# A change to a kernel

A Trainium2 kernel in raw Bass. Each change is traced through the code before it is run; then its result is given, and at the end why.

## The inputs

From the reference program:

~~~python
D_MODEL = 1024
BATCH = 1
SEQ = 256
DEPTH = 2
GRID_W = 64
CTX_LEN = 256
HEAD_DIM = 64
MIX_WIDTH = D_MODEL
N_MIX_HEADS = MIX_WIDTH // HEAD_DIM
N_DIR = 2
RET_HEADS = N_MIX_HEADS // 4
RET_WIDTH = RET_HEADS * HEAD_DIM
RET_CHUNK = 128
GDN_HEADS = N_MIX_HEADS // 4
GDN_WIDTH = GDN_HEADS * HEAD_DIM
GDN_CHUNK = 64
GDN_CONV = 5
SWA_HEADS = N_MIX_HEADS - RET_HEADS - GDN_HEADS
SWA_KV_HEADS = SWA_HEADS // 4
SWA_GROUP = SWA_HEADS // SWA_KV_HEADS
SWA_WIDTH = SWA_HEADS * HEAD_DIM
SWA_KV_WIDTH = SWA_KV_HEADS * HEAD_DIM
WINDOW = 128
ATTN_BLOCK = 128
ROPE_BASE = 10000.0
RET_COLS = 4 * RET_WIDTH
GDN_COLS = 4 * GDN_WIDTH + 2 * N_DIR * GDN_HEADS
SWA_COLS = SWA_WIDTH + 2 * SWA_KV_WIDTH
IN_COLS = RET_COLS + GDN_COLS + SWA_COLS
DENSE_FF = 2816
N_EXPERTS = 8
TOP_K = 2
EXPERT_FF = 3584
MOE_BLOCK = 128
N_DENSE_LAYERS = (DEPTH + 1) // 2
N_MOE_LAYERS = DEPTH // 2
EPS = 1e-6
kernel_name = 'hybrid_retention_deltanet_swa_moe_dit'
~~~

The reference program's inputs, by name, type and shape:

~~~text
x: float32 [1, 256, 1024]
c: float32 [1, 1024]
ctx: float32 [1, 256, 1024]
c_ctx: float32 [1024]
ada_w: float32 [2, 1024, 6144]
ada_b: float32 [2, 6144]
norm1_g: float32 [2, 1024]
w_in: float32 [2, 1024, 2832]
ret_decay: float32 [2, 2, 4]
ret_gn_g: float32 [2, 256]
gdn_conv_w: float32 [2, 5, 768]
gdn_a_log: float32 [2, 2, 4]
gdn_dt_bias: float32 [2, 2, 4]
gdn_norm_g: float32 [2, 64]
swa_sink: float32 [2, 8]
w_out: float32 [2, 1024, 1024]
norm2_g: float32 [2, 1024]
ffn_w1: float32 [1, 1024, 2816]
ffn_w3: float32 [1, 1024, 2816]
ffn_w2: float32 [1, 2816, 1024]
router_w: float32 [1, 1024, 8]
moe_w1: float32 [1, 8, 1024, 3584]
moe_w3: float32 [1, 8, 1024, 3584]
moe_w2: float32 [1, 8, 3584, 1024]
final_g: float32 [1024]
~~~

## The kernel

This version passes the check below. Parts that the changes do not touch are left out, as marked.

~~~python
from contextlib import ExitStack
import numpy as np
import concourse.bass as bass
from concourse import mybir
F32 = mybir.dt.float32
I32 = mybir.dt.int32
ALU = mybir.AluOpType
ACT = mybir.ActivationFunctionType
AX_X = mybir.AxisListType.X
P = 128
D = 1024
DT = D // P
# ... lines 13 to 58 left out
def const_table():
# ... lines 60 to 77 left out
    put("neg0", in_chunk(np.where(col >= row, 0.0, NEG)))
    put("neg1", in_chunk(np.where(col <= row, 0.0, NEG)))
# ... lines 80 to 84 left out
    kept = [(col // b == row // b) & np.where(row // b % 2 == 0, row >= col, row <= col) for b in LEVELS[1:]]
# ... lines 86 to 91 left out
    put("band", np.where(np.abs(i - j) <= 128, 0.0, NEG))
# ... lines 93 to 95 left out
    ang = np.where(f[:, None] < 16, (n // 64)[None, :], (n % 64)[None, :]).astype(np.float32) * inv[f % 16][:, None]
    put("cos", np.cos(ang))
    put("sin", np.sin(ang) * np.where(r % 64 < 32, -1.0, 1.0)[:, None])
# ... lines 99 to 120 left out
    def when(self, name, key):
        if self.known is None:
            return self.sem(name), 1
        return self.sem(name), self.known.at[name, key]
# ... lines 125 to 129 left out
def build(nc, A, out, ctab, known):
    ctx = ExitStack()
    with ctx:
        L = Ledger(nc, ctx, known)
        mark, when = L.mark, L.when
# ... lines 135 to 169 left out
        rqk, rv, sq, skd, sv, decay, smask, sc, pr, pt, krot, taps = carve(
            arena, (2048, 1024, 2048, 1024, 512, 2048, 3072, 1024, 1024, 1024, 512, 1024))
        oraw2, osq2, odev2 = ([x[:, i * 512:(i + 1) * 512] for i in range(2)] for x in (sc, pr, pt))
        rqk = rqk.rearrange("p (c n) -> p c n", c=4)
        rv = rv.rearrange("p (t n) -> p t n", t=TT)
        sq = sq.rearrange("p (c n) -> p c n", c=4)
# ... lines 176 to 180 left out
        gTB, gQ, gAA, gNT, gP1, gKD, gRW, gRU = zip(*(
            carve(arena, (2048, 1024, 2048, 1024, 1024, 1024, 1024, 1024)) for _ in range(2)))
# ... lines 183 to 247 left out
        def blocks(f):
            v = slot(where["up", f]).rearrange("p (h k w m n) -> p h k w m n", h=2, k=4, w=2, m=2)
# ... lines 250 to 254 left out
        def down_block(half, p):
            n = FF_PARTS[half][1] - FF_PARTS[half][0]
            v = slot(where["down", half, p])[:, 0:n * 2 * P].rearrange("p (k j i n) -> p k j i n", j=2, i=2, n=P)
# ... lines 258 to 266 left out
        def xblock(h, n):
            return hT[:, 4 * h:4 * h + 4, n * CTX:(n + 1) * CTX]
# ... lines 269 to 271 left out
        IN_PAIRS = [("gqk", 0), ("gqk", 1), ("gvz", 0), ("gvz", 1), ("sq", 0), ("sq", 1), ("rqk", 0), ("rqk", 1), ("rvg", 1)]
# ... lines 273 to 275 left out
        def in_blocks(i):
            name, q = IN_PAIRS[i]
            w = kslot(where[name, 0])
            return [[w[:, 4 * h:4 * h + 4, (2 * q + m) * P:(2 * q + m + 1) * P] for h in range(2)] for m in range(2)]
        def in_w(i, j):
            if j == 3:
                return in_blocks(i)[1][0]
# ... lines 283 to 286 left out
        def in_dst(i, m, n):
            name, q = IN_PAIRS[i]
# ... lines 289 to 291 left out
            to = zgate if name == "gvz" else rgate if name == "rvg" else sq if name == "sq" else rqk
            return to[:, c - 2 if i in (3, 8) else c, n * CTX:(n + 1) * CTX]
        def pair_done(eng, i):
            for name in ("q2", "q4", "q3"):
# ... lines 296 to 317 left out
            return spare[:, u % 2 * D:u % 2 * D + D]
        hg = hT[:, :, 0:P]
        sm_at = [0]
        def sml(n):
            sm_at[0] += n
            return small[:, sm_at[0] - n:sm_at[0]]
        ab = sml(64)
        spz, spe, spl = sml(32), sml(32), sml(32)
        gl = sml(32)
        beta = sml(32)
        gex = sml(128)
        gcs = sml(32)
        kdf = sml(32)
        bgf = sml(32)
        sdec_at = sm_at[0]
        sdec = sml(32)
        ssq = sml(32)
        mx, nmx, rsm, es, den = (sml(UNITS) for _ in range(5))
        lgt, lsum, l256, ln1, ealog = sml(8), sml(4), sml(8), sml(4), sml(8)
        sink8 = sml(8)
        root, rstd = sml(TT), sml(TT)
        hroot = sml(16).rearrange("p (t i q) -> p t i q", t=TT, i=2)
        assert sm_at[0] <= 616, sm_at
        router = sb("router", 64)[:, :].rearrange("p (k e) -> p k e", k=DT)
        rt = small[:, 0:352]
        rt_at = [0]
        def rts(n):
            rt_at[0] += n
            return rt[:, rt_at[0] - n:rt_at[0]]
        lgts = rts(16).rearrange("p (t e) -> p t e", t=2)
        sel = rts(16).rearrange("p (t e) -> p t e", t=2)
        wexp = rts(16).rearrange("p (t e) -> p t e", t=2)
        less, cmp1, cmp2 = (rts(64).rearrange("p (e f) -> p e f", e=8) for _ in range(3))
        rank, over, nm1, wsum, place, intf = rts(8), rts(8), rts(2), rts(2), rts(24), rts(12)
        nm4, third, third_at, n_spill = rts(4), rts(1), rts(SPILL), rts(1)
        itemf = small[:, 352:352 + 6 * (ITEMS + 1)]
        items = itemf.rearrange("p (i u) -> p i u", i=6)
        poolone = sb("poolone", 1)
        final_gain = xT[:, 0:4, 0:CTX]
        power = rt[:, 0:4].rearrange("p (t q) -> p t q", t=2)
        final_root, final_rstd = rt[:, 4:6], rt[:, 6:8]
        states = tmpB[:, 0:256].rearrange("p (d i n) -> p d i n", d=2, i=2)
        decayed = tmpB[:, 256:512].rearrange("p (d i n) -> p d i n", d=2, i=2)
        vnew = tmpA[:, 0:256]
        BOTH = [(t, d) for t in range(TT) for d in range(2)]
        def step_decay(n):
            at = [2 * (4 * d + t) * 2 + 2 * c for d, (t, c) in enumerate(steps(d)[n] for d in range(2))]
            apart = at[1] - at[0]
            x = small[:, sdec_at + at[0]:sdec_at + at[0] + 2 * apart].rearrange("p (d x) -> p d x", d=2)
            return x[:, :, 0:2].unsqueeze(3).broadcast_to([P, 2, 2, HD])
        VEC = [vecT[:, l * P:(l + 1) * P] for l in range(2)]
        modv = [m[:, :].rearrange("p (m v) -> p m v", v=2) for m in mods]
        condv = cond[:, :].rearrange("p (k n) -> p k n", k=DT)
        loads = []
        where = {}
        def load(key, s, pieces):
            loads.append((key, s, pieces))
            where[key] = s
        def wtile(ap, c0, n):
            return ap[:, c0:c0 + n].rearrange("(k p) n -> p k n", p=P)
        def kslot(s, n=512):
            return slot(s)[:, 0:DT * n].rearrange("p (k n) -> p k n", k=DT)
        def first_ada(s):
            return slot(s).rearrange("p (k n) -> p k n", k=4)
        def load_ada(l, n, s):
            load(("ada", l, n), s, [(kslot(s), wtile(A["ada_w"][l], n * 512, 512))])
        for l in range(2):
            if l == 0:
                for i in range(4):
                    m, h = divmod(i, 2)
                    load(("ada_first", m, h), 3 + i,
                         [(first_ada(3 + i), wtile(A["ada_w"][0], m * 1024, 1024)[:, 4 * h:4 * h + 4, :])])
            W = A["w_in"][l]
            for n, (name, c0) in enumerate((("gqk", 1024), ("gvz", 1536), ("kvab", None), ("sq", 2064),
# ... lines 392 to 398 stand in the diff
                load((name, l), at, pieces)
            if l == 0:
                for i, (la, n) in enumerate([(0, n) for n in range(4, 12)] + [(1, n) for n in range(12)]):
                    load_ada(la, n, i % 2)
            for n in range(2):
                load(("wo", l, n), n, [(kslot(n), wtile(A["w_out"][l], n * 512, 512))])
            if l == 0:
                s = 3
                for half, (f0, f1) in enumerate(FF_PARTS):
                    for f in range(f0, f1, 2):
                        v = kslot(s)
                        load(("up", f), s, [(v[:, :, 0:256], wtile(A["ffn_w1"][0], f * P, 256)),
                                            (v[:, :, 256:512], wtile(A["ffn_w3"][0], f * P, 256))])
                        s = 7 - s
                    n = f1 - f0
                    for p in range(DT // 2):
                        v = slot(s)[:, 0:n * 2 * P].rearrange("p (q n) -> p q n", q=n)
                        load(("down", half, p), s, [(v, A["ffn_w2"][0][f0 * P:f1 * P, p * 2 * P:(p + 1) * 2 * P].rearrange(
                            "(q p) n -> p q n", p=P))])
                        s = 7 - s
        phase_done = ctx.enter_context(nc.semaphore("phase_done"))
        AFTER_PHASE = {("up", 0): 2}
        SUMS_LEAVE = {("gqk", 1): "up_sums", ("gvz", 1): ("down_sums", 1), ("kvab", 1): ("down_sums", 0)}
        moe_used = ctx.enter_context(nc.semaphore("moe_used"))
        moe_slot_full = [ctx.enter_context(nc.semaphore(f"moe_slot_full{s}")) for s in range(HALVES)]
        (moe_sel_ready, moe_gathered, moe_rows_ready, moe_spread, moe_spread_ready, moe_silu_ready,
         moe_hid_ready, moe_turned, moe_hidT_ready, moe_y_ready, moe_scattered, moe_added, ints_ready,
         out_stored, moe_picks, rows_stored, index_picked, index_summed, index_ready, rows_fetched1, rows_fetched2) = [
             ctx.enter_context(nc.semaphore(n)) for n in (
             "moe_sel_ready", "moe_gathered", "moe_rows_ready", "moe_spread", "moe_spread_ready",
             "moe_silu_ready", "moe_hid_ready", "moe_turned", "moe_hidT_ready", "moe_y_ready",
             "moe_scattered", "moe_added", "ints_ready", "out_stored", "moe_picks",
             "rows_stored", "index_picked", "index_summed", "index_ready", "rows_fetched1", "rows_fetched2")]
        def parts(c):
            return range(4) if c < WCHUNKS - 1 else range(2)
        def joint(c):
            return c == WCHUNKS - 1
        def half(s):
            return ring[:, s * SLOT // 2:(s + 1) * SLOT // 2]
        def stream(chunks):
            order = []
            for i, c in enumerate(chunks):
                order += [("w13", c, b) for b in range(4)] if joint(c) else \
                    [("w1", c, b) for b in parts(c)] + [("w3", c, b) for b in parts(c)]
                if i:
                    order += [("w2", chunks[i - 1], b) for b in parts(chunks[i - 1])]
            return order + [("w2", chunks[-1], b) for b in parts(chunks[-1])]
        NPIECE = len(stream(WHOLE))
        assert NPIECE == 3 * HALVES
        def chunks_of(u):
            return PLAN[u][1] if type(u) is int else WHOLE
        def pieces_before(u):
            return sum(len(stream(c)) for _, c in PLAN[:u]) if type(u) is int else (u - 1) * NPIECE
        def chunks_before(u):
            return sum(len(c) for _, c in PLAN[:u]) if type(u) is int else (u - 1) * 4
        def column(u):
            return PLAN[u][0] if type(u) is int and u < STATIC else u - 1
        def moe_slot(u, n):
            return ((pieces_before(u) if type(u) is int else 0) + n + 4) % HALVES
        def landings(kind):
            return 32 if kind == "w13" else 16
        def landed(order, n, s):
            return sum(landings(k) for at, (k, c, b) in enumerate(order[:n + 1]) if moe_slot(0, at) == s)
        def slot_fills(u, n):
            s = moe_slot(u, n)
            if type(u) is int:
                before = [piece for _, c in PLAN[:u] for piece in stream(c)]
                return landed(before + stream(chunks_of(u)), len(before) + n, s)
            fixed = [piece for _, c in PLAN for piece in stream(c)]
            each = landed(stream(WHOLE), NPIECE - 1, s)
            return (u - 1) * each + (landed(fixed, len(fixed) - 1, s) - EXPERTS * each + landed(stream(WHOLE), n, s))
        def done_at(u, kind, c):
            kind = "w13" if joint(c) and kind != "w2" else kind
            return pieces_before(u) + max(n for n, (k, cc, b) in enumerate(stream(chunks_of(u))) if (k, cc) == (kind, c)) + 1
# ... lines 473 to 501 left out
        def weights(key):
            return when(f"slot_full{where[key]}", key)
# ... lines 504 to 515 left out
        def _(sp):
# ... lines 517 to 521 left out
            for key, s, pieces in loads:
                if key == ("sq", 0):
# ... lines 524 to 531 left out
                for i, (dst, src) in enumerate(pieces):
                    sp.dma_start(dst, src).then_inc(
                        *mark(f"slot_full{s}", key if i == len(pieces) - 1 else (key, i), 16))
                held[s] = key
            w1, w3, w2 = A["moe_w1"][0], A["moe_w3"][0], A["moe_w2"][0]
            def expert(u, e):
# ... lines 538 to 544 left out
                for n, (kind, c, b) in order:
                    s = moe_slot(u, n)
                    if first_item and n < HALVES:
                        if n == UNREAD[0]:
                            sp.wait_ge(*full(("u", 1, 3)))
                        elif n == 1:
# ... lines 551 to 591 left out
        def _(pe):
# ... lines 593 to 607 left out
            def ada_first():
# ... lines 609 to 615 left out
                for c in range(4):
                    ins = mm(psum[5][32 * c:32 * c + 32, :], condv[:, 4 * half + c, 6 - 2 * j:38 - 2 * j],
                             first_ada(where[piece])[:, c, i % 2 * 512:(i % 2 + 1) * 512], i == 0, i == 7)
# ... lines 619 to 621 left out
                elif i % 2:
                    ins.then_inc(*mark("ada_slot_used", piece))
                    L.note("released", piece, ("ada_slot_used", piece))
            def ada(count):
                for _ in range(count):
# ... lines 627 to 638 left out
                    for c in range(4):
                        k = 4 * half + c
                        ins = mm(psum[5][32 * c:32 * c + 32, :], condv[:, k, 6 - 2 * j:38 - 2 * j],
                                 kslot(where["ada", l, n])[:, k, :], (j, half) == (0, 0), (j, half) == (3, 1))
# ... lines 643 to 662 left out
                        ins = mm(o[GROUP * j:GROUP * (j + 1), 0:LAT], router_mod[:, k, :], xT[:, k, CTX:TOK],
                                 half == 0, half == 1)
                ins.then_inc(*filled("raw"))
            def logits():
                pe.wait_ge(*when("router_shift", 0))
                o = product("logits")
                mm(o[:, 16:24], const("ones"), shift_row)
                pe.wait_ge(*drained("raw"))
                for t in range(2):
                    ins = mm(o[:, 8 * t:8 * t + 8], raw_rows[:, t * P:(t + 1) * P], const("fold"))
                ins.then_inc(*filled("logits"))
            def norm(n, lo=0):
                if n == 3:
                    raw_logits()
                pe.wait_ge(*when("squares_added", (n, DT - 1)))
                o = product(("ss", n))
                for t in range(lo // P, TT):
                    ins = mm(o[:, t:t + 1], squares(n)[:, 0, t * P:(t + 1) * P], const("ones")[:, 0:1])
                ins.then_inc(*filled(("ss", n)))
                if n == 3:
                    logits()
                pe.wait_ge(*when("inverse_root", n))
                o = product(("rstd", n))
                for t in range(lo // P, TT):
                    ins = mm(o[:, t * P:(t + 1) * P], rstd[:, t:t + 1].to_broadcast([P, P]), ident)
                ins.then_inc(*filled(("rstd", n)))
            def by_channel(key, w, c, x, lo=0, ks=range(DT), banks=range(8)):
                o = product(key, banks)
                for k in ks:
                    ins = mm(o[:, lo:TOK], w[:, k, c * P:(c + 1) * P], x[:, k, lo:TOK], k == ks[0], k == ks[-1])
                ins.then_inc(*filled(key))
            def by_token(key, w, c0, n, t):
                o = product(key)
                for k in range(DT):
                    ins = mm(o[:, 0:n], hT[:, k, t * P:(t + 1) * P], w[:, k, c0:c0 + n], k == 0, k == DT - 1)
                ins.then_inc(*filled(key))
            late_at = [0]
            def late_half():
                i, half = divmod(late_at[0], 2)
                late_at[0] += 1
                key = (name, l, c) = LATE[i]
                source = ("gvz" if name == "z" else "rvg", l)
                if half == 0:
                    pe.wait_ge(*weights(source))
                    open_bank(pe, key, (5, 7)[i % 2])
                o, w = psum[L.at["bank", key]], kslot(where[source])
                for k in range(4 * half, 4 * half + 4):
                    if name == "rv":
                        ins = mm(o[:, 0:256], hT[:, k, c * P:(c + 1) * P], w[:, k, 0:256], k == 0, k == DT - 1)
                    else:
                        ins = mm(o[:, CTX:TOK], w[:, k, (2 + c) * P:(3 + c) * P], hT[:, k, CTX:TOK], k == 0, k == DT - 1)
                if half:
                    ins.then_inc(*filled(key))
                    if key == ("z", 1, 1) or i == len(LATE) - 1:
                        fill_frees(source, key)
            def in_product(name, i, a, x):
                o = product((name, i))
                for k in range(4):
                    ins = mm(o[:, 0:CTX], a[:, k, :], x[:, k, :], k == 0, k == 3)
                ins.then_inc(*filled((name, i)))
            def in_sum_product(name, i, j):
                pe.wait_ge(*when("wcomb", ("in", i, j)))
                if i == 0:
                    pe.wait_ge(*when("xcomb", ("in", j)))
                in_product(name, i, in_w(i, j), in_x(j))
            def in_rest(i):
                for name, j in (("q6", 2), ("q7", 3), ("q5", 1)):
                    in_sum_product(name, i, j)
                in_product("q4", i, in_blocks(i)[1][1], in_x(4))
                pe.wait_ge(*when("wcomb", ("in", i, 4)))
                in_product("q3", i, in_w(i, 4), xblock(1, 1))
            def in_pair(i):
                (a11, a12), _ = in_blocks(i)
                in_product("q1", i, a11, xblock(0, 0))
# ... lines 737 to 749 stand in the diff
                pe.wait_ge(*when("wcomb", ("in", 0, 4)))
                in_product("q3", 0, in_w(0, 4), xblock(1, 1))
                in_sum_product("q6", 0, 2)
                in_sum_product("q7", 0, 3)
                pe.wait_ge(*when("xcomb", ("in", 4)))
                in_product("q4", 0, in_blocks(0)[1][1], in_x(4))
                in_rest(1)
                fill_frees(("gqk", 0), ("q3", 1))
            def project_first():
                first_in_pairs()
                turn_vectors(1)
# ... lines 761 to 767 stand in the diff
                        for t in range(TT):
                            by_token(("vab", 0, t), w, P, 144, t)
                        fill_frees(("kvab", 0), ("vab", 0, TT - 1))
                    if q == 0 or name == "rvg":
                        pe.wait_ge(*weights((name, 0)))
                    in_pair(i)
                    if name == "rvg":
                        for t in range(TT):
                            by_token(("rv", 0, t), kslot(where[name, 0]), 0, 256, t)
                        fill_frees((name, 0), ("rv", 0, TT - 1))
                    elif q:
                        fill_frees((name, 0), ("q3", i))
            def project(l):
                if l == 0:
                    project_first()
                    return
                project_by_half()
                for name in ("kvab", "sq", "rqk"):
                    pe.wait_ge(*weights((name, l)))
                    w = kslot(where[name, l])
                    if name == "kvab":
                        keys = [(("sk", l), 0)]
                    else:
                        keys = [((name, l, c), c) for c in range(4)]
                    for key, c in keys:
                        keys_values = name == "kvab" or name == "rqk" and c >= 2
                        by_channel(key, w, c, hT, 0 if keys_values else CTX)
                    if name == "kvab":
                        for t in range(TT):
                            key = ("vab", l, t)
                            by_token(key, w, P, 144, t)
                    fill_frees((name, l), key)
            def window(l):
                pairs = window_pairs(l)
                banks = range(5) if l else range(6)
                def scores(j):
                    m, t = pairs[j]
                    nk = CTX if t < 2 else TOK
                    if j == 0:
                        pe.wait_ge(*drained(("sk", l)))
                        for c in range(4):
                            pe.wait_ge(*when("sq_ready", (l, c)))
                        pe.wait_ge(*when("sk_ready", l))
                    o = [product(("sc", l, j, p), banks) for p in range(2)]
                    for p in range(2):
                        hp = slice(p * HD, p * HD + HD)
                        mm(o[p][:, 0:nk], sq[hp, m, t * P:(t + 1) * P], skd[hp, m // 2, 0:nk])\
                            .then_inc(*filled(("sc", l, j, p)))
                def turn_probs(j):
                    for p in range(2):
                        pe.wait_ge(*when("probs", (l, j, p)))
                        o = product(("pt", l, j, p), banks)
                        for k in range(2 if pairs[j][1] < 2 else 4):
                            ins = turn(o[:, k * P:(k + 1) * P], prob(2 * j + p, 512)[:, k * P:(k + 1) * P])
                        ins.then_inc(*filled(("pt", l, j, p)))
                def values(j):
                    m, t = pairs[j]
                    key = so_key(l, m)
                    if t == pairs[0][1] and not (l and m % 2):
                        open_bank(pe, key, 6 if l else 6 + m % 2)
                    o = psum[L.at["bank", key]]
                    at = m % 2 * CTX + (t - 2) * P if l else t * P
                    nk = 2 if t < 2 else 4
                    for p in range(2):
                        pe.wait_ge(*drained(("pt", l, j, p)))
                    for k in range(nk):
                        for p in range(2):
                            ins = mm(o[p * HD:p * HD + HD, at:at + P],
                                     sv[:, k, (m // 2) * HD:(m // 2) * HD + HD],
                                     pT(j, p)[:, k * P:(k + 1) * P], k == 0, k == nk - 1)
                    if t == TT - 1 and (l == 0 or m % 2):
                        ins.then_inc(*filled(key))
                for j in range(len(pairs) + LAG + 1):
                    if j < len(pairs):
# ... lines 842 to 868 left out
            def retention_scores(l, i, part):
# ... lines 870 to 876 left out
                for j in range(2):
                    kt = j if part != 1 else 2 + j
                    for p in range(2):
                        hp = slice(p * HD, p * HD + HD)
                        ins = mm(o[p][:, j * 256:(j + 1) * 256], rqk[hp, 2 + i, kt * P:(kt + 1) * P], rqk[hp, i, qs])
# ... lines 882 to 980 left out
            def out_channel_part(c, ks):
                w = kslot(where["wo", 1, c // 4])
# ... lines 983 to 997 left out
            def delta(l):
# ... lines 999 to 1092 left out
                for n in range(8):
# ... lines 1094 to 1112 left out
                    for d, (t, c) in enumerate(at_step):
# ... lines 1114 to 1117 left out
                        elif d == 0:
# ... lines 1119 to 1144 left out
                    for i in range(2):
                        for d, (t, c) in enumerate(at_step):
# ... lines 1147 to 1156 left out
                            elif (i, d) == (1, 1):
# ... lines 1158 to 1162 left out
            def out_project_early(m):
# ... lines 1164 to 1170 left out
                for k in (0, 1, 4, 5, 6, 7):
                    mm(o[:, :], kslot(where["wo", 0, 0])[:, k, m * P:(m + 1) * P], oT[:, k, :], k == 0, False)
            def out_project(l, lo):
                for i in range(2):
                    pe.wait_ge(*when("mixed", (l, i)))
                for n in range(2):
                    pe.wait_ge(*weights(("wo", l, n)))
                    for c in range(4):
                        m = 4 * n + c
                        if l == 0 and m < EARLY:
                            for k in (2, 3):
                                ins = mm(psum[L.at["bank", ("wo", 0, m)]][:, :], kslot(where["wo", 0, 0])[:, k, m * P:(m + 1) * P], oT[:, k, :], False, k == 3)
                            ins.then_inc(*filled(("wo", 0, m)))
                            continue
                        by_channel(("wo", l, 4 * n + c), kslot(where["wo", l, n]), c, oT, lo,
# ... lines 1186 to 1203 left out
            def out_project_by_half():
                pe.wait_ge(*weights(("wo", 0, 1)))
                w = kslot(where["wo", 0, 1])
# ... lines 1207 to 1232 left out
            def project_by_half():
                pe.wait_ge(*weights(("gqk", 1)))
                w = [kslot(where[name, 1]) for name in ("gqk", "gvz")]
                def channel(c, cols, ks=range(DT)):
                    o = psum[L.at["bank", ("gc", 1, c)]]
                    for k in ks:
                        if (c, cols) == (2, CONTEXT):
                            pe.wait_ge(*when("mod_ctx", (2, k)))
# ... lines 1241 to 1257 left out
                for c in range(6):
# ... lines 1259 to 1261 left out
                    if c == 3:
                        fill_frees(("gqk", 1), ("gc", 1, 3))
            def ffn():
                for half, (f0, f1) in enumerate(FF_PARTS):
                    for f in range(f0, f1, 2):
                        pe.wait_ge(*weights(("up", f)))
                        (a11, a12), (a21, a22) = blocks(f)
                        for w in range(2):
# ... lines 1270 to 1275 left out
                            if u == (0, 0):
                                pe.wait_ge(*when("mod", (1, 3)))
                                quarter(("h1", (0, 0)), a11, xblock(0, 0), 0)
                                squares_sum(1, ("ss", 1), when("added_lat", (1, DT - 1)), (2, 3))
                                pe.wait_ge(*when("mod", (1, DT - 1)))
                                quarter(("h2", (0, 0)), a12, xblock(1, 0), 0)
                                spread_root(("rstd", 1), when("inverse_root", 1), (2, 3))
                                quarter(("h1", (0, 1)), a11, xblock(0, 0), 1)
                                quarter(("h2", (0, 1)), a12, xblock(1, 0), 1)
# ... lines 1285 to 1290 left out
                                quarter(("h3", u), wcomb(0, 4), xblock(1, 1), 0)
# ... lines 1292 to 1298 left out
                            for h, a in enumerate(() if u == (0, 1) else (a11, a12)):
                                quarter((f"h{h + 1}", u), a, xblock(h, 0))
# ... lines 1301 to 1305 left out
                            quarter(("h3", u), wcomb(f, 4), xblock(1, 1))
# ... lines 1307 to 1454 left out
            def item(u, deferred):
# ... lines 1456 to 1503 left out
                def turn_hidden(i):
# ... lines 1505 to 1507 left out
                    elif not first_item:
# ... lines 1509 to 1591 left out
        def _(act):
# ... lines 1593 to 1638 left out
            def norm(n, lo=0):
# ... lines 1640 to 1657 left out
                if n == 0:
                    for k in range(DT):
                        act.wait_ge(*when("normed", (n, k)))
                        fn(hT[:, k, 0:CTX], hT[:, k, 0:CTX], ACT.Identity, bias=mod[:, k, 1:2],
                           scale=mod[:, DT + k, 1:2]).then_inc(*mark("mod_ctx", (n, k)))
# ... lines 1663 to 1709 left out
            def norm_after_ffn():
# ... lines 1711 to 1727 left out
                for k in range(DT):
                    modulate(k, ctx_cols, 1, when("normed_ctx", (2, k)), "mod_ctx")
# ... lines 1730 to 1735 left out
            def first_products(lo, hi):
                for i in range(lo, hi):
                    key = ("q1", i)
                    act.wait_ge(*full(key))
                    if i >= 2:
                        act.wait_ge(*drained(("q2", i - 2)))
                        act.wait_ge(*drained(("q6", i - 2)))
                    fn(in_first[i % 2], bank(key)[:, 0:CTX], ACT.Copy).then_inc(*read(key))
            def project(l):
# ... lines 1745 to 1753 left out
                if l == 0:
                    first_products(2, len(IN_PAIRS))
# ... lines 1756 to 2058 left out
        def _(dve):
# ... lines 2060 to 2138 left out
            def in_weight_sums(i, js=(1, 2, 3, 4)):
                name, _ = IN_PAIRS[i]
                (a11, a12), (a21, a22) = in_blocks(i)
                terms = {1: (a21, a22, ALU.add), 2: (in_w(i, 1), a11, ALU.subtract), 3: (a11, a21, ALU.subtract),
                         4: (a12, in_w(i, 2), ALU.subtract)}
# ... lines 2144 to 2156 left out
            def in_x_sums(js):
                terms = {1: (xblock(0, 1), xblock(0, 0)), 2: (xblock(1, 1), in_x(1)),
                         3: (xblock(1, 1), xblock(0, 1)), 4: (xblock(1, 0), in_x(2))}
                for j in js:
                    if j == 1:
                        dve.wait_ge(*when("mod_ctx", (0, 3)))
                        for k in range(DT):
                            dve.wait_ge(*when("mod_late", (0, k)))
                    if j in (2, 4):
                        dve.wait_ge(*when("xcomb", ("in", j // 2)))
                    if j == 4:
                        dve.wait_ge(*when("mod_ctx", (0, DT - 1)))
                    a, b = terms[j]
                    v.tensor_tensor(in_x(j), a, b, ALU.subtract).then_inc(*mark("xcomb", ("in", j)))
            def in_combine(i):
                def combine(dst, x, name):
                    dve.wait_ge(*full((name, i)))
                    return v.tensor_tensor(dst, x, bank((name, i))[:, 0:CTX], ALU.add)
                dve.wait_ge(*drained(("q1", i)))
                if i:
                    pair_done(dve, i - 1)
                combine(in_dst(i, 0, 0), in_first[i % 2], "q2").then_inc(*read(("q2", i)))
                combine(in_partial2, in_first[i % 2], "q6").then_inc(*read(("q6", i)))
                dve.wait_ge(*drained(("q6", i)))
                combine(in_partial3, in_partial2, "q7").then_inc(*read(("q7", i)))
                dve.wait_ge(*drained(("q7", i)))
                combine(in_dst(i, 1, 1), in_partial3, "q5").then_inc(*mark("c22", ("in", i)))
                combine(in_partial2, in_partial2, "q5").then_inc(*read(("q5", i)))
                combine(in_dst(i, 1, 0), in_partial3, "q4").then_inc(*read(("q4", i)))
                dve.wait_ge(*drained(("q5", i)))
                combine(in_dst(i, 0, 1), in_partial2, "q3").then_inc(*read(("q3", i)))
            def rope_in_place(dst, name, mkey):
                x = dst[:, CTX:TOK]
                step(v.tensor_tensor(tmpA[:, 0:LAT], x, const("cos"), ALU.mult))
                for q in range(4):
                    o = slice(32 * q, 32 * q + 32)
                    i = slice(32 * (q ^ 1), 32 * (q ^ 1) + 32)
                    step(v.tensor_tensor(tmpB[o, 0:LAT], dst[i, CTX:TOK], const("sin")[o, :], ALU.mult))
                settle()
                v.tensor_tensor(x, tmpA[:, 0:LAT], tmpB[:, 0:LAT], ALU.add).then_inc(*mark(name, mkey))
                dve.wait_ge(*when(name, mkey))
            def rope(key, dst, name, mkey, lo=0):
                dve.wait_ge(*full(key))
                b = bank(key)
                if lo == 0:
                    step(v.tensor_copy(dst[:, 0:CTX], b[:, 0:CTX]))
                step(v.tensor_tensor(tmpA[:, 0:LAT], b[:, CTX:TOK], const("cos"), ALU.mult))
                for q in range(4):
                    o = slice(32 * q, 32 * q + 32)
                    i = slice(32 * (q ^ 1), 32 * (q ^ 1) + 32)
                    ins = v.tensor_tensor(tmpB[o, 0:LAT], b[i, CTX:TOK], const("sin")[o, :], ALU.mult)
                    if q < 3:
                        step(ins)
                ins.then_inc(*read(key))
                dve.wait_ge(*drained(key))
                v.tensor_tensor(dst[:, CTX:TOK], tmpA[:, 0:LAT], tmpB[:, 0:LAT], ALU.add).then_inc(*mark(name, mkey))
                dve.wait_ge(*when(name, mkey))
            def in_pairs(lo, hi):
                for i in range(lo, hi):
                    if 1 < i + 1 < len(IN_PAIRS):
                        in_weight_sums(i + 1)
                    in_combine(i)
                    name, q = IN_PAIRS[i]
                    if name in ("sq", "rqk"):
                        pair_done(dve, i)
                        to, mkey = (sq, "sq_ready") if name == "sq" else (rqk, "rqk_ready")
                        for c in (2 * q, 2 * q + 1):
                            rope_in_place(to[:, c, :], mkey, (0, c))
            def project(l):
                if l == 0:
                    in_weight_sums(0, (1,))
                    in_x_sums((1,))
                    in_weight_sums(0, (2, 3, 4))
                    in_x_sums((2, 3, 4))
                    in_weight_sums(1)
                    in_pairs(0, 2)
# ... lines 2233 to 2238 stand in the diff
                        ins = v.tensor_copy(skd[p * HD:(p + 1) * HD, g, :], krot[g * HD:(g + 1) * HD, :])
                        if (g, p) != (1, 1):
                            step(ins)
                ins.then_inc(*mark("sk_ready", l))
                for t in range(TT):
                    key = ("vab", l, t)
                    dve.wait_ge(*full(key))
                    step(v.tensor_copy(sv[:, t, :], bank(key)[:, 0:P]))
                    v.tensor_copy(ab[:, 16 * t:16 * t + 16], bank(key)[:, P:P + 16]).then_inc(*read(key))
                dve.wait_ge(*when("rows_in", (1, 3)))
                dve.wait_ge(*drained(("vab", l, 3)))
                for d in range(2):
                    ins = (v.tensor_tensor(
                        spz[:, 16 * d:16 * d + 16].rearrange("p (t h) -> p t h", t=TT),
                        ab.rearrange("p (t c) -> p t c", t=TT)[:, :, 4 * d:4 * d + 4],
# ... lines 2254 to 2260 stand in the diff
                    rope(("rqk", l, c), rqk[:, c, :], "rqk_ready", (l, c), needed(l) if c < 2 else 0)
                for t in range(0 if l else TT):
                    key = ("rv", l, t)
                    dve.wait_ge(*full(key))
                    v.tensor_copy(rv[:, t, :], bank(key)[:, 0:256]).then_inc(*read(key))
                dve.wait_ge(*when("gate_exps", l))
                step(v.scalar_tensor_tensor(out=gl, in0=spz, scalar=0.0, in1=spl, op0=ALU.max, op1=ALU.add))
                step(v.tensor_scalar(beta, beta, 1.0, None, ALU.add))
                step(v.tensor_scalar(lgt, lgt, -1.0, None, ALU.mult))
                settle()
                step(v.reciprocal(beta, beta))
                step(v.tensor_tensor(lsum, lgt[:, 0:4], lgt[:, 4:8], ALU.add))
                step(v.tensor_scalar(l256, lgt, 256.0, None, ALU.mult))
                step(v.tensor_scalar(ln1, lgt[:, 4:8], -1.0, None, ALU.mult))
                for d in range(2):
                    g = gl[:, 16 * d:16 * d + 16].rearrange("p (t h) -> p t h", t=TT)
                    ins = v.scalar_tensor_tensor(
                        out=g, in0=g, scalar=-1.0, in1=ealog[:, 4 * d:4 * d + 4].unsqueeze(1).broadcast_to([P, TT, 4]),
                        op0=ALU.mult, op1=ALU.mult)
                    ins.then_inc(*mark("log_decay", l if d else (l, 0)))
                settle()
            def decay_args(l, h):
                m = dec(h)
                step(v.tensor_scalar(tmpA[:, :], const("diff"), lsum[:, h:h + 1], 0.0, ALU.mult, ALU.min))
                settle()
                v.scalar_tensor_tensor(out=m[:, 512:1024], in0=const("diff"), scalar=ln1[:, h:h + 1],
                                       in1=tmpA[:, :], op0=ALU.mult, op1=ALU.add)\
                    .then_inc(*mark("decay_args", (l, h)))
            def decay_sums(l, h):
                m = dec(h)
                dve.wait_ge(*when("decays_exp", (l, h)))
                step(v.tensor_tensor(m[:, 512:1024], m[:, 512:1024], const("diag2"), ALU.mult))
                step(v.tensor_tensor(m[:, 0:512], m[:, 0:512], growth(h), ALU.add))
            def window(l):
                pairs = window_pairs(l)
                def scored(j):
                    m, t = pairs[j]
                    nk = CTX if t < 2 else TOK
                    cols = pair_cols(j)
                    for p in range(2):
                        i = 2 * j + p
                        b = bank(("sc", l, j, p))
                        dve.wait_ge(*full(("sc", l, j, p)))
                        if t >= 2:
                            far = slice(640 - 128 * t, 768 - 128 * t)
                            step(v.tensor_tensor(b[:, far], b[:, far],
                                                 const("band")[:, 128:256] if t == 2 else const("band")[:, 256:384],
                                                 ALU.add))
                            settle()
                        step(v.reduce_max(mx[:, i % UNITS:i % UNITS + 1], b[:, 0:nk], AX_X))
                    settle()
                    if j >= UNITS // 2:
                        for p in range(2):
                            dve.wait_ge(*when("probs", (l, j - UNITS // 2, p)))
                    step(v.scalar_tensor_tensor(out=nmx[:, cols], in0=mx[:, cols], scalar=-SCALE,
                                                in1=sink8[:, 2 * m:2 * m + 2], op0=ALU.mult, op1=ALU.min))
                    settle()
                    v.tensor_tensor(es[:, cols], nmx[:, cols], sink8[:, 2 * m:2 * m + 2], ALU.subtract)\
                        .then_inc(*mark("scored", (l, j)))
                def normalize(j):
                    cols = pair_cols(j)
                    dve.wait_ge(*when("exped", (l, j)))
                    step(v.tensor_tensor(den[:, cols], rsm[:, cols], es[:, cols], ALU.add))
                    settle()
                    v.reciprocal(den[:, cols], den[:, cols]).then_inc(*mark("divisor", (l, j)))
                def late_copy(key):
                    name, _, c = key
                    dve.wait_ge(*full(key))
                    if name == "rv":
                        ins = v.tensor_copy(rv[:, c, :], bank(key)[:, 0:256])
                    else:
                        ins = v.tensor_copy((zgate if name == "z" else rgate)[:, c, CTX:TOK], bank(key)[:, CTX:TOK])
                    ins.then_inc(*read(key))
                step(v.tensor_scalar(sink8, rows[:, 32 * l + 24:32 * l + 32], -1.0, None, ALU.mult))
# ... lines 2335 to 2577 left out
            def norm_by_half():
# ... lines 2579 to 2615 left out
                for h in range(2):
# ... lines 2617 to 2623 left out
                    if h == 0:
                        dve.wait_ge(*when("mod", (1, 3)))
                        v.tensor_tensor(xcomb(1), xblock(0, 1), xblock(0, 0), ALU.subtract).then_inc(*mark("xcomb", 1))
# ... lines 2627 to 2629 left out
                v.tensor_tensor(xcomb(2), xblock(1, 1), xcomb(1), ALU.subtract).then_inc(*mark("xcomb", 2))
            def weight_sums(f):
# ... lines 2632 to 2635 left out
                elif f >= 4:
                    dve.wait_ge(*full(("h3", (f - 4, 1))))
                (a11, a12), (a21, a22) = blocks(f)
                for i, a, b, op in ((1, a21, a22, ALU.add), (2, wcomb(f, 1), a11, ALU.subtract),
                                    (3, a11, a21, ALU.subtract), (4, a12, wcomb(f, 2), ALU.subtract)):
# ... lines 2641 to 2693 left out
            def ffn():
                def input_sums():
                    dve.wait_ge(*when("xcomb", 2))
                    for i, a, b in ((3, xblock(1, 1), xblock(0, 1)), (4, xblock(1, 0), xcomb(2))):
                        v.tensor_tensor(xcomb(i), a, b, ALU.subtract).then_inc(*mark("xcomb", i))
                for half, (f0, f1) in enumerate(FF_PARTS):
                    for f in range(f0, f1, 2):
                        pair = hid_pair(f - f0)
                        for w in range(2):
# ... lines 2703 to 2736 left out
                            elif w == 0:
# ... lines 2738 to 2745 left out
                    for p in range(DT // 2):
# ... lines 2747 to 2750 left out
                        elif half == 0:
# ... lines 2752 to 3082 left out
        def _(pool):
# ... lines 3084 to 3129 left out
            def delta(l):
# ... lines 3131 to 3144 left out
                for lv in range(6):
                    for t in range(TT):
                        if lv == 0:
                            pool.wait_ge(*when("both_keys", (l, t)))
                        elif lv == 2:
                            pool.wait_ge(*when("ST_first", (l, t)))
                        elif lv > 2:
# ... lines 3152 to 3185 left out
def kernel(**inputs):
# ... lines 3187 to 3193 left out
    for _ in range(2):
        nc = _bacc.Bacc("TRN2", target_bir_lowering=False, num_devices=1)
        A = {n: nc.dram_tensor(f"in_{n}_dram", inputs[n].shape, _mybir.dt.float32, kind="ExternalInput").ap()
# ... lines 3197 to 3202 left out
~~~

## The check

Each version is built for the chip and then run in the instruction-level simulator with its race detector on. The run must end, and the outputs must be finite and agree with the reference within bounds. A version can fail by a data race, a semaphore race, a deadlock, NaN or inf, wrong values, a read of memory that it has not written, or a refusal by the build. The simulator fills memory that was never written with NaN and refuses most reads of bytes that still belong to an earlier tile.

## Change 1, to the kernel above

~~~diff
--- before.py
+++ after.py
@@ -392,7 +392,9 @@
                                             ("rqk", 0), ("rvg", 512))):
                 at = (2, 1, 0, 2, 0, 0)[n] if l else n % 3
                 v = kslot(at)
-                if name == "kvab":
+                if (name, l) == ("gqk", 0):
+                    pieces = [(v[:, 4 * h:4 * h + 4, :], wtile(W, c0, 512)[:, 4 * h:4 * h + 4, :]) for h in range(2)]
+                elif name == "kvab":
                     pieces = [(v[:, :, 0:256], wtile(W, 2576, 256)), (v[:, :, 256:272], wtile(W, 2048, 16))]
                 else:
                     pieces = [(v, wtile(W, c0, 512))]
@@ -737,13 +739,14 @@
                 in_product("q2", i, a12, xblock(1, 0))
                 in_rest(i)
             def first_in_pairs():
+                pe.wait_ge(*when(f"slot_full{where['gqk', 0]}", (("gqk", 0), 0)))
+                pe.wait_ge(*when("mod_ctx", (0, 3)))
+                for i in range(2):
+                    in_product("q1", i, in_blocks(i)[0][0], xblock(0, 0))
                 pe.wait_ge(*weights(("gqk", 0)))
+                pe.wait_ge(*when("mod_ctx", (0, DT - 1)))
                 for i in range(2):
-                    (a11, a12), _ = in_blocks(i)
-                    pe.wait_ge(*when("mod_ctx", (0, 3)))
-                    in_product("q1", i, a11, xblock(0, 0))
-                    pe.wait_ge(*when("mod_ctx", (0, DT - 1)))
-                    in_product("q2", i, a12, xblock(1, 0))
+                    in_product("q2", i, in_blocks(i)[0][1], xblock(1, 0))
                 in_sum_product("q5", 0, 1)
                 for k in range(DT):
                     pe.wait_ge(*when("mod_late", (0, k)))
@@ -761,7 +764,7 @@
                 for i, (name, q) in enumerate(IN_PAIRS):
                     if i < 2:
                         continue
-                    if name == "sq" and q == 0:
+                    if name == "rqk" and q == 0:
                         pe.wait_ge(*weights(("kvab", 0)))
                         w = kslot(where["kvab", 0])
                         by_channel(("sk", 0), w, 0, hT)
@@ -2233,6 +2236,7 @@
                     vectors(1)
                     in_pairs(2, 4)
                     dve.wait_ge(*when("table_in", "all"))
+                    in_pairs(4, 6)
                 rope(("sk", l), krot, "sk_rot", l)
                 for g in range(2):
                     for p in range(2):
@@ -2254,7 +2258,7 @@
                         rows[:, 32 * l + 16 + 4 * d:32 * l + 20 + 4 * d].unsqueeze(1).broadcast_to([P, TT, 4]), ALU.add))
                     ins.then_inc(*mark("gate_args", l if d else (l, 0)))
                 if l == 0:
-                    in_pairs(4, len(IN_PAIRS))
+                    in_pairs(6, len(IN_PAIRS))
                 for c in range(4 if l else 0):
                     rope(("sq", l, c), sq[:, c, :], "sq_ready", (l, c), needed(l))
                 for c in range(4 if l else 0):
~~~

### Trace

1. Hunks in order.
- Load list: the `("gqk", 0)` fill of ring slot 0 becomes two DMAs, k rows 0..3 and 4..7 of `v`. They use `slot_full0` and the mark keys `(("gqk", 0), 0)` and `("gqk", 0)`.
- `first_in_pairs`: PE waits for the first piece and for `mod_ctx` 3, then runs q1 of pairs 0 and 1. It then waits for the whole key and `mod_ctx` 7, and runs q2 of pairs 0 and 1. The PSUM bank order changes from q1(0), q2(0), q1(1), q2(1) to q1(0), q1(1), q2(0), q2(1).
- `project_first`: the `kvab` products (sk and four vab) move from before pair 4 to before pair 6.
- DVE `project`: `in_pairs(4, 6)` moves ahead of the sk rope.
- DVE `project`: the later call becomes `in_pairs(6, len(IN_PAIRS))`.

2. Are the pieces legal, and do they cover the old fill? `kslot(0)` gives `[128, 8, 512]`. The pieces are `v[:, 0:4, :]` and `v[:, 4:8, :]`, each `[128, 4, 512]` against a source slice of the same shape. Dim 0 remains the 128 partitions and the last dim is a contiguous run of 512. Bytes and placement are unchanged, and there is no growth. This closes.

3. Is the wait key the one that is marked? The issue loop is `sp.dma_start(dst, src).then_inc(*mark(f"slot_full{s}", key if i == len(pieces) - 1 else (key, i), 16))`. For key `("gqk", 0)`, i=0 marks `(("gqk", 0), 0)` and i=1 marks `("gqk", 0)`. `when(f"slot_full{where['gqk', 0]}", (("gqk", 0), 0))` names the first one. `at = n % 3` is 0 for n=0, so the semaphore is `slot_full0`. The fills listed earlier are `ada_first` in slots 3..6, so none of them counts on slot 0. With 16 per mark, the first piece stands at 16 and the second at 32. The name resolves.

4. Does 16 on `slot_full0` mean that the first piece has landed? The loop body over `pieces` consists of just the `dma_start` and its `then_inc`; no wait separates i=0 from i=1. The unseen lines 524 to 531 stand before the inner loop, so they cannot separate the two. Both DMAs can therefore be in flight, each adding to `slot_full0`.
Under "Why a DMA increments its semaphore by 16 and not by 1", the Trainium skill's DMA page states that the increment is made of separate +1 writes from engines that finish independently, and that two DMAs in flight on one semaphore can fill each other's count. Each piece has 128 partitions as its slowest dim, so k = 16. A possible count is 12 engines finished with piece 0 and 4 of those also finished with piece 1: 12 + 4 = 16. PE then passes while four engines' shares of piece 0 have not landed.

5. Could ordering on SP's queue repair this? Both DMAs are issued from `sp`. The same page says that completion is not FIFO per issuing engine and that nothing orders DMAs across the 16 engines. On one engine the strongly ordered +1 covers that engine's own earlier writes. It says nothing of the other engines, so a fast engine may post two increments before a slow one posts its first. The suspicion stands.

6. Could PE's next wait cover the first one? `pe.wait_ge(*when("mod_ctx", (0, 3)))` follows a ScalarE increment on hT, which depends on `normed`. No printed line ties that to the gqk load. Then `in_product("q1", i, in_blocks(i)[0][0], xblock(0, 0))` reads `w[:, 0:4, ...]`, bytes of piece 0. `pe.wait_ge(*weights(("gqk", 0)))` for 32 comes only after both q1 products. Nothing closes the gap; the wait for 16 can be met by different sets of increments, and the q1 reads rest on it.

7. Do the other split fills already have this fault? `kvab` also has two pieces on one semaphore, but the reads shown wait on `weights(("kvab", 0))`, the last mark. For `up`, PE waits on `weights(("up", f))`, again the last. A total needs every increment of both DMAs, so those waits are sound. The new wait is the one shown that stops at a prefix.

8. Does the bank order of the first pairs deadlock? The choice made by `product` is left out. With plain rotation over eight banks, the first eight products are q1(0), q1(1), q2(0), q2(1), q5(0), q3(0), q6(0), q7(0). Then q4(0) reuses the bank of q1(0), and in `in_rest(1)` q6(1) reuses that of q1(1), q7(1) that of q2(0), and q5(1) that of q2(1). The `if i >= 2` waits in `first_products` do not hold back q1(1) on ScalarE, though the call for pairs 0 and 1 is not printed. DVE drains q2(0) as the first combine of pair 0 and q2(1) as the first of pair 1; the latter needs pair 0 complete, whose last product q4(0) precedes q6(1). Under rotation no cycle forms.

9. Do the q2 products see hT rows 4..7? They follow the wait for `mod_ctx` `(0, DT - 1)`, and the 32 on `slot_full0` covers both weight pieces. This closes.

10. Does moving `kvab` upset the ring? At layer 0 the slots are gqk 0, gvz 1, kvab 2, sq 0, rqk 1, rvg 2. The sq fill needs gqk freed, which follows q3(1). The rqk fill needs gvz freed, at pair 3. The rvg fill needs kvab freed, which now occurs after pair 5 and before PE first waits for rvg at pair 8. No earlier load in the SP list depends on kvab's release. The SP special case for `("sq", 0)` is only partly printed and gives no cycle here.

11. Do PE and DVE still agree? PE now runs pairs 2, 3, 4, 5, sk, vab, 6, 7, 8. DVE runs `in_pairs(2, 4)`, the table wait, `in_pairs(4, 6)`, the sk rope, the vab copies, then pairs 6..8. The orders match. At i=5 DVE calls `in_weight_sums(6)`, which needs rqk weights; that load depends on gvz, not on kvab. ScalarE's `first_products(2, 9)` awaits DVE drains of pair i-2 only, for example pair 4 before q1(6), and DVE now does that earlier.

12. Does the early rope on sq read unloaded constants or clash on scratch? `rope_in_place` reads `const("cos")` and `const("sin")` after `dve.wait_ge(*when("table_in", "all"))`, which precedes `in_pairs(4, 6)`. Its tmpA and tmpB uses end with a settled add and a wait on `sq_ready` before the sk rope writes them. This closes.

13. Weighing: the reordering traces cleanly as far as it is printed. The fault is the PE wait for 16 on `slot_full0`, met first, before the first input product. Wrong q1 weights are possible on some schedules, but the ambiguous wait is in the program on all of them, so the race detector should name it. The forecast is a semaphore race, with the unordered DMA write against the PE read as its consequence.

Verdict before the run: it fails with a semaphore race (chance of passing: 8 in 100).

### Result

The version failed with a semaphore race.

~~~text
SemaphoreRace: PE (I-2165) waits for semaphore $142 slot_full0 >= 16, which can be met by SP (I-60) (incremented it to 16) and also by SP (I-61) (incremented it to 32): on hardware the wait may pass after either.
~~~

## Trying a fix

Steps 4 and 6 found it. `SP (I-60)` is the piece marked `(("gqk", 0), 0)`, `SP (I-61)` the piece marked `("gqk", 0)`, and `PE (I-2165)` the new wait for 16 on `slot_full0`. The second piece must be issued only after the first has landed.

~~~diff
--- before.py
+++ after.py
@@ -533,4 +533,6 @@
                     sp.wait_ge(phase_done, 4 * AFTER_PHASE[key])
                 for i, (dst, src) in enumerate(pieces):
+                    if (key, i) == (("gqk", 0), 1):
+                        sp.wait_ge(*when(f"slot_full{s}", (key, 0)))
                     sp.dma_start(dst, src).then_inc(
                         *mark(f"slot_full{s}", key if i == len(pieces) - 1 else (key, i), 16))
~~~

SP now waits for 16 before issuing the second piece, so that increment follows those the PE wait counts. The awaited DMA is already issued, so no cycle forms. No semaphore is added, and 32 still covers both pieces for every reader. Later loads are issued after the wait. The remaining risk is a second fault in the moved `kvab` products, the bank order or left-out lines. Chance of passing: 80 in 100.

The patched version passed the check.

The run confirms that, with the SP wait, the kernel passes the check with its split fill, bank order and `kvab` move in place; no chip ran the patched version. The patch cures the fault. It gives up the overlap of the two pieces, and SP holds its later loads until the first lands, a dependency that they did not have before. A semaphore of its own for the first piece would keep both. No hunk was tested alone.

## Why change 1 failed

The deciding rule is in the Trainium skill's DMA page: a DMA's 16 arrives as single increments from engines that finish independently, and two DMAs in flight on one semaphore can fill each other's count. Before the change one DMA filled the slot, and PE awaited `weights(("gqk", 0))`, its full count, before any q1. In the failing version a chip could read q1 weights too early (not run).

The trace in hindsight. Steps 3 to 6 decided it and hold. The patched version keeps the whole change, so the run settles for the checker the doubts of steps 8 and 10 to 12, the changed bank order of the first pairs included. It proves neither step 8's rotation, assumed for the left-out `product`, nor step 10's reading of the left-out lines for the `("sq", 0)` case.

To carry over. When one fill is split into several DMAs on one semaphore so that a consumer can start early, check whether any wait names a count below the total while a later piece may already be in flight. Such a prefix count does not show that the first piece has landed.
